# A change to a kernel

A Trainium2 kernel in raw Bass. Each change is traced through the code before it is run; then its result is given, and at the end why.

## The inputs

From the reference program:

~~~python
D_MODEL = 1024
BATCH = 1
SEQ = 1024
DEPTH = 1
D_MIX = D_MODEL
D_REC = D_MIX // 2
N_REC_BLOCKS = 8
REC_BLOCK = D_REC // N_REC_BLOCKS
CONV_WIDTH = 4
RGLRU_C = 8.0
D_ATT = D_MIX - D_REC
HEAD_DIM = 64
N_HEADS = D_ATT // HEAD_DIM
Q_BLOCK = 128
D_IN_PROJ = 2 * D_REC + 3 * D_ATT + N_HEADS
N_EXPERTS = 32
TOP_K = 4
D_EXPERT = D_MODEL
SWIGLU_LIMIT = 7.0
SWIGLU_ALPHA = 1.702
EXPERT_BLOCK = 128
EPS = 1e-6
kernel_name = "hybrid_rglru_fox_moe_layer"
_drawn_inputs = setup_inputs
def setup_inputs(seed: int = 0) -> dict:
    key = jax.random.key(seed)
    ks = jax.random.split(key, 24)
    f32 = jnp.float32
    L = DEPTH
    def nrm(k, shape, scale):
        return jax.random.normal(k, shape, f32) * scale
    a0 = jax.random.uniform(ks[9], (L, D_REC), f32, 0.9, 0.999)
    sig = a0 ** (1.0 / RGLRU_C)
    rg_lambda = jnp.log(sig) - jnp.log1p(-sig)
    return {
        "x": nrm(ks[0], (BATCH, SEQ, D_MODEL), 1.0),
        "ln1_w": 1.0 + nrm(ks[1], (L, D_MODEL), 0.02),
        "w_in": nrm(ks[2], (L, D_MODEL, D_IN_PROJ), D_MODEL ** -0.5),
        "conv_w": nrm(ks[3], (L, CONV_WIDTH, D_REC), CONV_WIDTH ** -0.5),
        "conv_b": nrm(ks[4], (L, D_REC), 0.02),
        "w_rg_a": nrm(ks[5], (L, N_REC_BLOCKS, REC_BLOCK, REC_BLOCK), REC_BLOCK ** -0.5),
        "b_rg_a": nrm(ks[6], (L, D_REC), 0.02),
        "w_rg_i": nrm(ks[7], (L, N_REC_BLOCKS, REC_BLOCK, REC_BLOCK), REC_BLOCK ** -0.5),
        "b_rg_i": nrm(ks[8], (L, D_REC), 0.02),
        "rg_lambda": rg_lambda,
        "b_forget": jax.random.uniform(ks[10], (L, N_HEADS), f32, 1.0, 4.0),
        "q_norm_w": 1.0 + nrm(ks[11], (L, HEAD_DIM), 0.02),
        "k_norm_w": 1.0 + nrm(ks[12], (L, HEAD_DIM), 0.02),
        "rec_out_norm_w": 1.0 + nrm(ks[13], (L, D_REC), 0.02),
        "attn_out_norm_w": 1.0 + nrm(ks[14], (L, D_ATT), 0.02),
        "w_out": nrm(ks[15], (L, D_MIX, D_MODEL), D_MIX ** -0.5),
        "ln2_w": 1.0 + nrm(ks[16], (L, D_MODEL), 0.02),
        "w_router": nrm(ks[17], (L, D_MODEL, N_EXPERTS), D_MODEL ** -0.5),
        "b_router": nrm(ks[18], (L, N_EXPERTS), 0.01),
        "w_gate_up": nrm(ks[19], (L, N_EXPERTS, D_MODEL, 2 * D_EXPERT), D_MODEL ** -0.5),
        "b_gate_up": nrm(ks[20], (L, N_EXPERTS, 2 * D_EXPERT), 0.02),
        "w_down": nrm(ks[21], (L, N_EXPERTS, D_EXPERT, D_MODEL), D_EXPERT ** -0.5),
        "b_down": nrm(ks[22], (L, N_EXPERTS, D_MODEL), 0.02),
    }
def setup_inputs(seed=0):
    import zlib
    import numpy as np
    out = dict(_drawn_inputs(seed))
    spreads = {}
    factors = {'b_rg_a': 4.714,
     'b_rg_i': 4.983,
     'q_norm_w': 2.759,
     'k_norm_w': 2.759,
     'b_gate_up': 6.825,
     'b_down': 7.832}
    for name, (base, spread) in spreads.items():
        noise = np.random.default_rng([zlib.crc32(name.encode()), seed]).standard_normal(out[name].shape)
        drawn = base * np.exp(spread * noise) if base else spread * noise
        out[name] = __import__('jax').numpy.asarray(drawn.astype(out[name].dtype))
    for name, factor in factors.items():
        out[name] = (out[name] * factor).astype(out[name].dtype)
    return out
~~~

## The kernel

This version passes the check below. Parts that the changes do not touch are left out, as marked.

~~~python
from contextlib import ExitStack
import concourse.bass as bass
from concourse import mybir
P = 128
D = 1024
S = 1024
T = S // P
KT = D // P
DR = 512
CT = DR // P
H, HD = 8, 64
TAPS = 4
E_, TOPK = 32, 4
CHUNK = 256
# ... lines 15 to 20 stand in the diff
EPS = 1e-6
LIMIT, ALPHA = 7.0, 1.702
F32, F32R, BF16, F16, I32, U32 = (mybir.dt.float32, mybir.dt.float32r, mybir.dt.bfloat16, mybir.dt.float16,
                                  mybir.dt.int32, mybir.dt.uint32)
ACT = mybir.ActivationFunctionType
ALU = mybir.AluOpType
AX = mybir.AxisListType
KIB = 1024
# ... lines 29 to 32 left out
        self.eng, self.sem, self.n = eng, sem, 0
# ... lines 34 to 37 left out
def stage_a(nc, m, a):
    with ExitStack() as ctx:
        def at(name, shape, dt, off):
            return nc.alloc_sbuf_tensor_at("A_" + name, shape, dt, offset=m.base + off)
        def sem(name):
            m.done_sems.append(nc.alloc_semaphore(name="A_" + name))
            return m.done_sems[-1]
        def psum(name, shape):
            return ctx.enter_context(nc.psum_tensor("A_" + name, shape, F32))
# ... lines 47 to 51 left out
        w_hi = [at(f"w_hi{i}", [P, KT, P], F32R, o + 4 * KIB * (3 + i)) for i in range(2)]
        w_lo = [at(f"w_lo{i}", [P, KT, P], F32R, o + 4 * KIB * (5 + i)) for i in range(2)]
# ... lines 54 to 102 left out
        w_in_s = [sem(f"w_in{i}") for i in range(3)]
# ... lines 104 to 113 left out
        tables, hi_s, mid_s, rest_s, rs_mm = (sem(n) for n in ("tables", "hi_s", "mid_s", "rest_s", "rs_mm"))
# ... lines 115 to 144 left out
        def _(pool):
# ... lines 146 to 171 left out
            for c in range(CT):
                for half in range(2):
                    lo, hi = half * HD, (half + 1) * HD
                    pool.dma_start(wa[lo:hi, c, :], a.w_rg_a[0, 2 * c + half]).then_inc(wblk_in, 16)
                    pool.dma_start(wi[lo:hi, c, :], a.w_rg_i[0, 2 * c + half]).then_inc(wblk_in, 16)
# ... lines 177 to 191 left out
        def _(act):
            step = Chain(act, act_step)
            def split_hi(n):
                act.wait_ge(w_in_s[n % 3], 16 * (n // 3 + 1))
                if n < 16:
                    if n >= 2:
                        act.wait_ge(proj_s, n - 1)
                    act.activation(w_hi[n % 2][:], w_st[n % 3][:], ACT.Copy).then_inc(whi_s, 1)
                else:
                    if n == 16:
                        act.wait_ge(rec_s, CT)
                    act.activation(v_hi[:, :, (n - 16) * P:(n - 15) * P], w_st[n % 3][:], ACT.Copy).then_inc(whi_s, 1)
            def squares(t):
# ... lines 205 to 207 left out
                act.activation(rscale[:], x_rows[:, t, :], ACT.Square, accum_out=ss[:, t:t + 1]).then_inc(squared, 1)
# ... lines 209 to 211 left out
            def h_part(g):
                half, k = g // KT, g % KT
                act.wait_ge(turned, g + 1)
                act.activation(h_hi[:, k, half * 512:(half + 1) * 512], p_g[g % 2][:, g // 2 % 2, :], ACT.Copy,
                               scale=ln1[:, k:k + 1]).then_inc(h_hi_s, 1)
# ... lines 217 to 233 left out
            def recur(c):
# ... lines 235 to 237 left out
                act.activation(rgate[:], p_g[0][:].rearrange("p a b -> p (a b)"), ACT.Sigmoid,
                               bias=b_a[:, c:c + 1]).then_inc(sig_s, 1)
                for b in range(2):
                    r, o_ = slice(b * HD, (b + 1) * HD), (b + 1) % 2 * HD
                    ins = act.activation(igate[r, :], p_g[1][o_:o_ + HD].rearrange("p a b -> p (a b)"), ACT.Sigmoid,
                                         bias=b_i[r, c:c + 1])
# ... lines 244 to 247 left out
                act.activation(rgate[:], rgate[:], ACT.Tanh, scale=decay_pos[:, c:c + 1]).then_inc(tanh_s, 1)
# ... lines 249 to 251 left out
            for n in range(16):
# ... lines 253 to 256 left out
                if n < 8 and n % 2 == 0:
# ... lines 258 to 260 left out
                    act.activation(u_pad[:, TAPS - 1:TAPS - 1 + S], pin, ACT.Copy).then_inc(u_s, 1)
                    if n == 0:
# ... lines 263 to 267 left out
                        act.activation(zexp[:, 0:CT], zabs[:, 0:CT], ACT.Exp, scale=-1.0).then_inc(lam_exp, 1)
# ... lines 269 to 276 left out
                else:
# ... lines 278 to 280 left out
                    act.activation(m.qk[:, j, :], pin, ACT.Copy).then_inc(qk_s, 1)
# ... lines 282 to 292 left out
                    if j == 1:
                        act.wait_ge(lam_abs, 2)
                        act.activation(zexp, zabs, ACT.Exp, scale=-1.0).then_inc(lam_exp, 1)
# ... lines 296 to 322 left out
        def _(dve):
            step = Chain(dve, dve_step)
            def split_lo(n):
                dve.wait_ge(whi_s, n + 1)
                hi = w_hi[n % 2][:] if n < 16 else v_hi[:, :, (n - 16) * P:(n - 15) * P]
                lo = w_lo[n % 2][:] if n < 16 else v_lo[:, :, (n - 16) * P:(n - 15) * P]
                dve.tensor_tensor(lo, w_st[n % 3][:], f32(hi), ALU.subtract).then_inc(wlo_s, 1)
# ... lines 330 to 475 left out
        def _(pe):
# ... lines 477 to 534 left out
            def gates(c):
# ... lines 536 to 541 left out
                for half in range(2):
                    for g, w in enumerate((wa, wi)):
                        for b in range(2):
                            r, o_ = slice(b * HD, (b + 1) * HD), (b + g) % 2 * HD
# ... lines 546 to 590 left out
            for t in range(T):
                if t >= 4:
                    pe.wait_ge(v_act, t - 3)
                for k in range(KT):
                    r = slice(t * P, (t + 1) * P)
                    o_ = p_in[(t // 2) % 2][:, t % 2, :]
# ... lines 597 to 603 left out
def stage_b(nc, m, a):
    with ExitStack() as ctx:
        def at(name, shape, dt, off):
            return nc.alloc_sbuf_tensor_at("B_" + name, shape, dt, offset=m.base + off)
        def sem(name):
            return ctx.enter_context(nc.semaphore("B_" + name))
        c_key = at("c_key", [P, H, S], F32, 0)
        wide = [at(f"wide{i}", [P, S], F32, (48 + 4 * i) * KIB) for i in range(3)]
# ... lines 612 to 620 left out
        p_t = ctx.enter_context(nc.psum_tensor("B_p_t", [P, S], F32))
        p_o = [ctx.enter_context(nc.psum_tensor(f"B_p_o{i}", [P, DR], F32)) for i in range(2)]
# ... lines 623 to 631 left out
        blocks = [(T - 1 - q, q) for q in range(T // 2)]
# ... lines 633 to 668 left out
        def _(pe):
# ... lines 670 to 679 left out
            def score_pair(n):
# ... lines 681 to 693 left out
                for e in range(2):
                    pe.matmul(p_s[e][:, L - P:L], m.ident_b[:], m.mask_b[:], start=False, stop=True,
                              skip_group_check=True).then_inc(score_mm, 1)
# ... lines 697 to 718 left out
            def weigh(u, side):
# ... lines 720 to 726 left out
                for b in range(i + 1):
                    for e in range(2):
                        ins = pe.matmul(p_o[0][e * HD:(e + 1) * HD, o:o + P], m.v[:, b, (h + e) * HD:(h + e + 1) * HD],
                                        turned_of(n + e)[:, b * P:(b + 1) * P], start=b == 0, stop=b == i,
                                        skip_group_check=True)
# ... lines 732 to 769 left out
        def _(act):
# ... lines 771 to 775 left out
            def exps(n):
                L = P * (where(n)[0] + 1)
                act.wait_ge(neg_s, n + 1)
                act.activation(tile_of(n)[:, 0:L], tile_of(n)[:, 0:L], ACT.Exp, bias=neg_top[:, n:n + 1],
                               accum_out=m.row_sum[:, n:n + 1]).then_inc(exp_s, 1)
# ... lines 781 to 827 left out
        def _(dve):
# ... lines 829 to 834 left out
            def subtract(n):
# ... lines 836 to 845 left out
                dve.tensor_tensor_reduce(out=tile_of(n)[:, 0:L], in0=p_s[n % 2][:, 0:L], in1=c_key[:, h, 0:L],
                                         scale=1.0, scalar=-3.0e38, op0=ALU.subtract, op1=ALU.max,
                                         accum_out=top[:, n:n + 1]).then_inc(score_s, 1)
# ... lines 849 to 910 left out
def stage_c(nc, m, a):
    with ExitStack() as ctx:
        def at(name, shape, dt, off):
            return nc.alloc_sbuf_tensor_at("C_" + name, shape, dt, offset=m.base + off)
        def sem(name):
            return ctx.enter_context(nc.semaphore("C_" + name))
# ... lines 917 to 931 left out
        p_o = [ctx.enter_context(nc.psum_tensor(f"C_p_o{i}", [P, D], F32)) for i in range(2)]
# ... lines 933 to 989 left out
        def _(act):
# ... lines 991 to 1004 left out
            for t in range(T):
# ... lines 1006 to 1019 left out
                act.activation(h2t[t % 2][:, 4:8, :].rearrange("p k n -> p (k n)"), p_m[1][:], ACT.Copy).then_inc(h2t_s, 1)
        @block.vector
        def _(dve):
            step = Chain(dve, dve_step)
            for c in range(CT):
                dve.wait_ge(mix_hi_s, c + 1)
                dve.tensor_tensor(mix_lo[:, c, :], m.rec[:, c, :], f32(mix_hi[:, c, :]), ALU.subtract).then_inc(mix_lo_s, 1)
            for half in range(2):
# ... lines 1028 to 1032 left out
                if half == 0:
                    for i in range(2):
                        k = KT - 2 + i
                        dve.wait_ge(wo_hi_s, i + 1)
                        dve.tensor_tensor(m.wo_lo[:, k, :], wo_raw[:, k, :], f32(m.wo_hi[:, k, :]),
                                          ALU.subtract).then_inc(wo_lo_s, 1)
                for c in range(CT):
                    dve.wait_ge(mix_hi_s, CT + 4 * half + c + 1)
                    dve.tensor_tensor(mix_lo[:, CT + c, r], m.att[:, c, r], f32(mix_hi[:, CT + c, r]),
                                      ALU.subtract).then_inc(mix_lo_s, 1)
# ... lines 1043 to 1074 left out
        def _(pe):
            def part(t, ks):
                r = slice(t * P, (t + 1) * P)
                for half in range(2):
                    w = slice(half * 512, (half + 1) * 512)
                    for k in ks:
                        if t == 0 and k < CT:
                            pe.wait_ge(mix_lo_s, k + 1)
                        o_ = p_o[t % 2][:, w]
# ... lines 1084 to 1140 left out
def stage_d(nc, m, a):
# ... lines 1142 to 1144 left out
    TK = T * TOPK
    NG = TK // GROUP
    UP = 2.0 ** 15
    with ExitStack() as ctx:
        place = [16 * NSLOT * KIB]
        gaps = [(112 * KIB, 124 * KIB), (144 * KIB, 152 * KIB)]
        def at(name, shape, dt):
            n = 2 if dt == F16 else 4
            for s_ in shape[1:]:
                n *= s_
            off = place[0]
            for lo, hi in gaps:
                if off < hi and off + n > lo:
                    off = hi
            place[0] = off + -(-n // 64) * 64
            assert place[0] <= 186 * KIB - 8 * KIB or off >= 181 * KIB or place[0] <= 180 * KIB
            return nc.alloc_sbuf_tensor_at("D_" + name, shape, dt, offset=m.base + off)
        def sem(name):
            return ctx.enter_context(nc.semaphore("D_" + name))
# ... lines 1164 to 1168 left out
        kind, share, upto, start = (at(n, [P, NV, E_], F32) for n in ("kind", "share", "upto", "start"))
# ... lines 1170 to 1199 left out
        def _(sp):
# ... lines 1201 to 1204 left out
            for q in range(NSLOT):
                sp.dma_start(m.w_st[q][:], weights_of(a, e, q)).then_inc(m.w_in[q], 16)
# ... lines 1207 to 1219 left out
        def _(act):
# ... lines 1221 to 1223 left out
            act.activation(m.bias[:], p_b[:, 0:24, :].rearrange("p j e -> p e j"), ACT.Copy).then_inc(bias_s, 1)
        @block.vector
        def _(dve):
            step = Chain(dve, dve_step)
            dve.tensor_tensor(ex[:], m.top8[:, :, 0:TOPK], m.top8[:, :, 0:1].to_broadcast([P, T, TOPK]),
                              ALU.subtract).then_inc(gap_s, 1)
# ... lines 1230 to 1293 left out
            step(dve.tensor_tensor(ex_lo[:], ex_q, ex_hi[:], ALU.subtract))
            for g in range(NG):
                dve.tensor_tensor(val_gate[:, g, 0], one_hi[:, g], spread(ex_hi[:], SLOTB), ALU.mult)
                dve.tensor_tensor(val_gate[:, g, 1], one_hi[:, g], spread(ex_lo[:], SLOTB), ALU.mult).then_inc(gate_s, 1)
# ... lines 1298 to 1303 stand in the diff
                                          op0=ALU.mult, op1=ALU.add))
        @block.tensor
        def _(pe):
            for t in range(T):
# ... lines 1308 to 1333 left out
NSLOT = 6
# ... lines 1335 to 1338 left out
    else:
        src = a.w_down[0][bass.ds(e, 1), :, (q - 4) * n:(q - 3) * n]
    return src.rearrange("o (k p) n -> p (o k) n", p=P)
# ... lines 1342 to 1347 stand in the diff
    NC = 12
    NG = 8
    CW = 256
    RI = 4
    NP = 4
    FREE = 2
    def slot(c):
        return (c // 4) * 2 + c % 2 if c < NG else 4 + (c - NG) // 2
    def part(c):
        return (c // 2) % 2 if c < NG else c % 2
    with ExitStack() as ctx:
        def at(name, shape, dt, off):
            return nc.alloc_sbuf_tensor_at(tag + "_" + name, shape, dt, offset=m.base + off)
        def sem(name):
            return ctx.enter_context(nc.semaphore(tag + "_" + name))
        w_st = m.w_st if fast else [at(f"w_st{i}", [P, KT, 2 * CW], F32, 16 * KIB * i) for i in range(NSLOT)]
        o = 16 * NSLOT
        if fast:
            w_hi = [at(f"w_hi{i}", [P, KT, CW], F16, (o + 4 * i) * KIB) for i in range(RI)]
            w_lo = [at(f"w_lo{i}", [P, KT, CW], F16, (o + 4 * (RI + i)) * KIB) for i in range(RI)]
        o += 8 * RI
        if fast:
            x_hi, x_lo = (at(n, [P, KT, CHUNK], F16, (o + 4 * i) * KIB) for i, n in enumerate(("x_hi", "x_lo")))
        else:
# ... lines 1372 to 1377 stand in the diff
        gate, sig, up = ([at(f"{n}{i}", [P, 2, CHUNK], F32, (168 + 4 * q + 2 * i) * KIB) for i in range(2)]
                         for q, n in enumerate(("gate", "sig", "up")))
        bias = at("bias", [P, 24], F32, 180 * KIB)
# ... lines 1381 to 1387 stand in the diff
        ln2 = at("ln2", [P, KT], F32, 180 * KIB + 576)
        ln2_peak = at("ln2_peak", [P, 1], F32, 180 * KIB + 640)
        p_g, p_u, p_d, p_t = ([ctx.enter_context(nc.psum_tensor(f"{tag}_{n}{i}", [P, 2, 256], F32)) for i in range(2)]
                              for n in ("p_g", "p_u", "p_d", "p_t"))
        w_in = m.w_in if fast else [sem(f"w_in{i}") for i in range(NSLOT)]
        hi_s, lo_s, gu_mm, d_mm = sem("hi_s"), sem("lo_s"), sem("gu_mm"), sem("d_mm")
        gate_s, up_s, yt_s, y_rows_s = sem("gate_s"), sem("up_s"), sem("yt_s"), sem("y_rows_s")
        sig_s, prod_s, a_s = sem("sig_s"), sem("prod_s"), sem("a_s")
        x_mm, x_hi_s, x_lo_s, y_mm = sem("x_mm"), sem("x_hi_s"), sem("x_lo_s"), sem("y_mm")
        gathered, scattered = m.gathered if fast else sem("gathered"), sem("scattered")
        bias_s, gates_s, idx_s = sem("bias_s"), sem("gates_s"), sem("idx_s")
        restored = sem("restored")
        cleared, gone_s, warm_s = sem("cleared"), sem("gone_s"), sem("warm_s")
# ... lines 1401 to 1412 stand in the diff
                    body(i, CHUNK)
                return
            lo = 0
            for v, w in enumerate(WIDTHS):
                hi = eng.value_load(m.bounds[0:1, v:v + 1], min_val=0, max_val=ITEMS - 1)
                with eng.If(hi > lo):
                    with eng.Fori(lo, hi) as i:
                        body(i, w)
                    eng.nop()
                lo = hi
        def expert(eng, i):
            return eng.value_load(m.items[0:1, bass.ds(i, 1)], min_val=0, max_val=E_ - 1)
# ... lines 1425 to 1434 left out
        def _(sp):
            def load(e, q):
                sp.dma_start(w_st[q][:], weights_of(a, e, q)).then_inc(w_in[q], 16)
            if fast:
                sp.dma_start(ln2[:], a.ln2_w[0].rearrange("(p k) -> p k", k=KT)).then_inc(ln2_in, 16)
            n_items = count(sp)
            def run():
                if fast:
                    e1 = expert(sp, 1)
                    sp.wait_ge(lo_s, 3)
                    load(e1, 0)
                    sp.wait_ge(lo_s, 4)
                    load(e1, 1)
                else:
# ... lines 1449 to 1474 stand in the diff
                sp.sem_inc(gone_s, 1)
            if_any(sp, n_items, run)
        @block.gpsimd
        def _(pool):
            def gather(i, k):
                pool.tensor_copy(idx_in[:], m.rows_in[:, bass.ds(i * NB, NB)]).then_inc(idx_s, 1)
                pool.wait_ge(idx_s, k)
                pool.sem_inc(gone_s, 1)
# ... lines 1483 to 1486 left out
            def send(i):
                pool.wait_ge(y_rows_s, FREE + NP * i + 2)
                pool.sem_inc(gone_s, 1)
# ... lines 1490 to 1493 left out
            n_items = count(pool)
            def run():
# ... lines 1496 to 1498 left out
                if fast:
                    pool.sem_inc(cleared, 1)
                    pool.sem_inc(idx_s, 1)
                    pool.sem_inc(gone_s, 1)
# ... lines 1503 to 1512 left out
                pool.memset(y_t[:], 0.0).then_inc(yt_s, FREE)
                pool.wait_ge(yt_s, FREE)
                pool.memset(y_rows[:], 0.0).then_inc(y_rows_s, FREE)
                pool.wait_ge(y_rows_s, FREE)
                pool.sem_inc(gate_s, FREE)
                pool.sem_inc(up_s, FREE)
                pool.wait_ge(x_mm, NP)
                pool.wait_ge(gathered, 16 * NB)
                gather(1, 2)
                def body(i, w):
                    send(i)
                    pool.tensor_copy(gates[:], m.gates[:, bass.ds(i * NB, NB)]).then_inc(gates_s, 1)
                    pool.wait_ge(x_mm, NP * (i + 2))
# ... lines 1526 to 1530 left out
                by_class(pool, n_items, body)
                send(n_items)
                pool.wait_ge(gathered, 16 * NB * (n_items + 2))
                pool.wait_ge(scattered, 16 * NB * (n_items + 1))
                pool.sem_inc(gone_s, 1)
            if_any(pool, n_items, run)
# ... lines 1537 to 1543 stand in the diff
                n = min(w - b * P, P)
                act.activation((x_hi if fast else x_f)[:, k0:k0 + 4, b * P:b * P + n],
                               p_t[g % 2][:].rearrange("p a (b n) -> p (a b) n", n=P)[:, :, 0:n], ACT.Copy, scale=SX
                               ).then_inc(x_hi_s, x_step(w))
            def y_part(i, j, nb):
                act.wait_ge(y_mm, NP * i + (j + 2) % NP + 1)
# ... lines 1550 to 1552 left out
                for b in range(nb):
                    ins = act.activation(y_rows[:, b, j * CW:(j + 1) * CW], p_t[j % 2][:, b, :], ACT.Copy,
                                         scale=gates[:, b:b + 1])
                ins.then_inc(y_rows_s, 1)
            n_items = count(act)
            def run():
                for g in range(NP):
                    x_part(0, g, CHUNK)
                    if fast and g == 1:
                        act.wait_ge(w_in[slot(0)], 16)
                        split_hi(0)
                if fast:
                    for c in range(1, RI):
                        act.wait_ge(w_in[slot(c)], 16)
                        split_hi(c)
                def body(i, w):
                    def sigmoid(j):
                        act.wait_ge(gate_s, FREE + NP * i + j + 1)
                        act.activation(sig[j % 2][:, :, 0:w], gate[j % 2][:, :, 0:w], ACT.Sigmoid, scale=ALPHA / S1
                                       ).then_inc(sig_s, 1)
                    def y_bias(j):
# ... lines 1574 to 1593 stand in the diff
                        x_part(i + 1, g, w)
                    for j in range(NP):
# ... lines 1596 to 1601 stand in the diff
            if_any(act, n_items, run)
        @block.vector
# ... lines 1604 to 1622 stand in the diff
                dve.wait_ge(x_hi_s, NP * i + x_step(w) * (g + 1))
                b = g // 2
                n = min(w - b * P, P)
                for h in range(2):
                    q = 4 * (g % 2) + 2 * h
                    r = (slice(None), slice(q, q + 2), slice(b * P, b * P + n))
                    ins = dve.scalar_tensor_tensor(out=x_lo[r], in0=p_t[g % 2][:, h, :].rearrange("p (b n) -> p b n", n=P)[:, :, 0:n],
                                                   scalar=SX, in1=x_hi[r], op0=ALU.mult, op1=ALU.subtract)
                ins.then_inc(x_lo_s, x_step(w))
            n_items = count(dve)
            def run():
# ... lines 1634 to 1639 stand in the diff
                        split_lo(c + 1, c, True)
                def body(i, w):
                    e = expert(dve, i)
                    dve.wait_ge(yt_s, FREE + NP * i)
                    of_expert = m.bias[:, bass.ds(e, 1), :].rearrange("p o j -> p (o j)")
                    dve.tensor_scalar(bias[:, 0:8], of_expert[:, 0:8], S1, None, ALU.mult)
                    dve.tensor_scalar(bias[:, 8:16], of_expert[:, 8:16], 1.0, S1, ALU.add, ALU.mult)
                    dve.tensor_copy(bias[:, 16:24], of_expert[:, 16:24]).then_inc(bias_s, 1)
                    def clip_gate(j):
                        if j == 0:
                            dve.wait_ge(bias_s, i + 1)
                        dve.wait_ge(gu_mm, NG * i + 2 * j + 1)
# ... lines 1652 to 1655 left out
                    def gate_times_sig(j):
                        dve.wait_ge(sig_s, NP * i + j + 1)
                        dve.tensor_tensor(gate[j % 2][:, :, 0:w], gate[j % 2][:, :, 0:w], sig[j % 2][:, :, 0:w],
                                          ALU.mult).then_inc(prod_s, 1)
                    def clip_up(j):
                        dve.wait_ge(gu_mm, NG * i + 2 * j + 2)
                        for h in range(2):
                            ins = dve.tensor_scalar(up[j % 2][:, h, 0:w], p_u[j % 2][:, h, 0:w],
                                                    bias[:, 8 + 2 * j + h:9 + 2 * j + h], S1 * (LIMIT + 1.0),
                                                    ALU.add, ALU.min)
                        ins.then_inc(up_s, 1)
                    def product(j):
                        dve.wait_ge(prod_s, NP * i + j + 1)
# ... lines 1669 to 1677 stand in the diff
                            clip_gate(j)
# ... lines 1679 to 1694 stand in the diff
                        ins.then_inc(judge_s, 1)
                        dve.wait_ge(judge_s, k)
                    dve.wait_ge(fold_s, 2 * (n_items + 1))
                    dve.wait_ge(ln2_in, 16)
                    judge(dve.tensor_scalar(total_all[:], total_all[:], 0.0, 0.0, ALU.mult, ALU.is_equal), 1)
                    judge(dve.tensor_reduce(out_of[:, 1:2], peak_min[:], AX.X, ALU.min), 2)
                    judge(dve.tensor_reduce(ln2_peak[:], ln2[:], AX.X, ALU.max, apply_absolute_value=True), 3)
# ... lines 1702 to 1708 stand in the diff
                    judge(dve.tensor_scalar(ln2_peak[0:1, :], p_g[0][0:1, 0, 0:1], 0.5, None, ALU.is_gt), 9)
                    judge(dve.tensor_tensor(m.n_redo[:], ln2_peak[0:1, :], m.n_items[:], ALU.mult), 10)
            if_any(dve, n_items, run)
        @block.tensor
        def _(pe):
            def turn_rows(i, g, w, free):
                if g == 0:
                    pe.wait_ge(gathered, 16 * NB * (i + 1))
                free()
                for q in range(4):
                    k = 4 * (g % 2) + q
                    ins = pe.transpose(p_t[g % 2][:, q // 2, (q % 2) * P:(q % 2 + 1) * P],
                                       rows[:, g // 2, k * P:(k + 1) * P], m.ident[:])
                ins.then_inc(x_mm, x_step(w))
            def turn_y(i, j, w):
                nb = blocks(w)
                if j < 2:
                    pe.wait_ge(yt_s, FREE + NP * i + j + 1)
                    pe.wait_ge(x_out_s, NP * (i + 1) + x_step(w) * (2 * nb - 1 + j))
                else:
                    pe.wait_ge(yt_s, FREE + NP * i + j - 3)
                    pe.wait_ge(y_rows_s, FREE + NP * i + j - 3)
                for b in range(nb):
                    for h in range(2):
                        ins = pe.transpose(p_t[j % 2][:, b, h * P:(h + 1) * P],
                                           y_t[:, 2 * j + h, b * P:(b + 1) * P], m.ident[:])
                ins.then_inc(y_mm, 1)
            n_items = count(pe)
            def run():
                for g in range(NP):
                    turn_rows(0, g, CHUNK, lambda: pe.wait_ge(x_out_s, g - 1) if g >= 2 else None)
                if fast:
                    for _ in range(12):
# ... lines 1742 to 1759 stand in the diff
                                ins = pe.matmul(banks[:, h, 0:w], staged(c)[:, k, h * P:(h + 1) * P], x[:, k, 0:w],
                                                start=h == 0 and k == 0, stop=k == KT - 1, skip_group_check=True)
                        if k1 == KT:
                            ins.then_inc(gu_mm if c < NG else d_mm, 1)
                    pe.wait_ge(x_out_s, NP * (i + 1))
                    for c in range(NG):
                        j = c // 2
                        pe.wait_ge(gate_s if c % 2 == 0 else up_s, NP * i + j + 1)
# ... lines 1768 to 1774 stand in the diff
                        if c < 2:
# ... lines 1776 to 1804 stand in the diff
                if fast:
                    pe.wait_ge(bad_s, 1)
                    pe.matmul(p_g[0][0:1, 0, 0:1], ln2_peak[:], ln2_peak[:], start=True, stop=True).then_inc(bad_mm, 1)
            if_any(pe, n_items, run)
class Memory:
    pass
def build(nc, a, stages="ABCDEF"):
# ... lines 1812 to 1814 left out
    def at(name, shape, dt, off):
        return nc.alloc_sbuf_tensor_at(name, shape, dt, offset=m.base + off)
# ... lines 1817 to 1834 left out
    NI = ITEMS + 1
    o = 188 * KIB
    m.bias = at("bias", [P, E_, 24], F32, o)
    m.rows_in = at("rows_in", [P, NB * NI], U32, o + 3 * KIB)
    m.rows_out = at("rows_out", [P, NB * NI], U32, o + 3 * KIB + 512)
    m.gates = at("gates", [P, NB * NI], F32, o + 4 * KIB)
    m.items = at("items", [1, NI + 1], I32, o + 4 * KIB + 512)
# ... lines 1842 to 1847 stand in the diff
        for s_ in shape[1:]:
            n *= s_
        off = place[0]
        place[0] += -(-n // 64) * 64
# ... lines 1852 to 1880 left out
    with ExitStack() as ctx:
        m.w_st = [at(f"E_w_st{q}", [P, KT, 512], F32, 16 * KIB * q) for q in range(NSLOT)]
        m.w_in = [ctx.enter_context(nc.semaphore(f"E_w_in{q}")) for q in range(NSLOT)]
# ... lines 1884 to 1907 left out
~~~

## The check

Each version is built for the chip and then run in the instruction-level simulator with its race detector on. The run must end, and the outputs must be finite and agree with the reference within bounds. A version can fail by a data race, a semaphore race, a deadlock, NaN or inf, wrong values, a read of memory that it has not written, or a refusal by the build. The simulator fills memory that was never written with NaN and refuses most reads of bytes that still belong to an earlier tile. The race detector takes semaphore waits and drains, with what follows from them, as order. Queue order serves between TensorE's matmuls and transposes, except in the row-tile case below; on another engine it does not order a compute instruction's write after an earlier compute instruction's read, whatever the distance. It also counts as data races, when nothing orders them, two engines on one PSUM bank and 32-partition quadrant, reads included; two matmuls from different row tiles of one tiling mode into one bank and quadrant; and two Pool instructions in which different Q7 cores both read or both write the same 16 partitions, the cores being counted from each operand's start partition. A wait on an engine's compute instruction covers its earlier compute instructions. Most reads of SBUF or PSUM bytes last written under another tensor's name are refused, padding included.

## Change 1, to the kernel above

~~~diff
--- before.py
+++ after.py
@@ -15,6 +15,7 @@
 NB = CHUNK // P
 WIDTHS = (256, 192, 184, 176, 168, 160, 152, 144, 136, 128, 112, 96)
 NV = len(WIDTHS)
+HALVES = 144
 GROUP = 8
 FINE = 8
 ITEMS = E_ + TOPK * S // CHUNK
@@ -1298,6 +1299,9 @@
             step(dve.tensor_tensor(sums_f[:], ids_f[:], m.spare[:].rearrange("p a b -> p (a b)"), ALU.min))
             step(dve.tensor_copy(m.rows_out[:], sums_f[:]))
             step(dve.tensor_copy(m.bounds[:], upto[0:1, :, E_ - 1]))
+            last_wide = WIDTHS.index(HALVES)
+            step(dve.scalar_tensor_tensor(out=m.n_wide[:], in0=upto[0:1, NV - 1, E_ - 1:E_], scalar=-1.0,
+                                          in1=upto[0:1, last_wide, E_ - 1:E_], op0=ALU.add, op1=ALU.min))
             dve.wait_ge(gate_mm, 1)
             step(dve.tensor_scalar(low_part[:], p_gate[:, 1, :], 1.0 / UP, None, ALU.mult))
             step(dve.scalar_tensor_tensor(out=m.gates[:], in0=p_gate[:, 0, :], scalar=1.0 / UP, in1=low_part[:],
@@ -1342,6 +1346,7 @@
 def stage_e(nc, m, a, fast):
     SW, SX = (2.0 ** 8, 2.0 ** 4) if fast else (1.0, 2.0 ** 12)
     S1 = SW * SX
+    SA = 2.0 ** 10
     LOW = 2.0 ** -2
     LN_LOW, LN_HIGH = 2.0 ** -6, 100.0
     tag = "E" if fast else "G"
@@ -1372,6 +1377,8 @@
             x_f = at("x_f", [P, KT, CHUNK], F32, o * KIB)
         o += 8
         a_f = at("a_f", [P, KT, CHUNK], F32, o * KIB)
+        if fast:
+            a_hi, a_lo = (at(n, [P, KT, CHUNK], F16, (o + 4 * i) * KIB) for i, n in enumerate(("a_hi", "a_lo")))
         rows = at("rows", [P, NB, D], F32, 144 * KIB)
         y_t = at("y_t", [P, KT, CHUNK], F32, 152 * KIB)
         y_rows = at("y_rows", [P, NB, D], F32, 160 * KIB)
@@ -1381,7 +1388,7 @@
         gates = at("gates", [P, NB], F32, 180 * KIB + 128)
         idx_in = at("idx_in", [P, NB], U32, 180 * KIB + 192)
         idx_out = at("idx_out", [P, NB], U32, 180 * KIB + 256)
-        total, total_all, peak, peak_min = (at(n, [P, NG], F32, 181 * KIB + 64 * i)
+        total, total_all, peak, peak_min = (at(n, [P, NC], F32, 181 * KIB + 64 * i)
                                             for i, n in enumerate(("total", "total_all", "peak", "peak_min")))
         warm = at("warm", [P, 1], F32, 180 * KIB + 704)
         out_of = at("out_of", [P, 4], F32, 180 * KIB + 512)
@@ -1401,12 +1408,16 @@
         peak_s, fold_s, ln2_in, judge_s, bad_s, bad_mm = (sem(n) for n in (
             "peak_s", "fold_s", "ln2_in", "judge_s", "bad_s", "bad_mm"))
         x_out_s = x_lo_s if fast else x_hi_s
+        down_hi_s, down_lo_s, down_peak_s, act_s, act_hi_s = (sem(n) for n in (
+            "down_hi_s", "down_lo_s", "down_peak_s", "act_s", "act_hi_s"))
         def staged(c):
             return w_st[slot(c)][:, :, part(c) * CW:(part(c) + 1) * CW]
         def blocks(w):
             return -(-w // P)
         def x_step(w):
             return NP // (2 * blocks(w))
+        def halves(w):
+            return fast and w >= HALVES
         def by_class(eng, n_items, body):
             if not fast:
                 with eng.Fori(0, n_items) as i:
@@ -1449,26 +1460,48 @@
                     e0 = expert(sp, 0)
                     for q in range(NSLOT):
                         load(e0, q)
-                with sp.Fori(0, n_items - 1) as i:
-                    e_next = expert(sp, i + 1)
-                    if fast:
-                        e_later = expert(sp, i + 2)
-                        sp.wait_ge(lo_s, NG * i + 7)
-                        load(e_next, 2)
-                        sp.wait_ge(lo_s, NG * i + 8)
-                        load(e_next, 3)
-                        sp.wait_ge(lo_s, NG * i + NG + 3)
-                        load(e_later, 0)
-                        sp.wait_ge(lo_s, NG * i + NG + 4)
-                        load(e_later, 1)
-                    else:
+                def load_up(i, e_next):
+                    sp.wait_ge(lo_s, NG * i + 7)
+                    load(e_next, 2)
+                    sp.wait_ge(lo_s, NG * i + 8)
+                    load(e_next, 3)
+                def load_later(i):
+                    e_later = expert(sp, i + 2)
+                    sp.wait_ge(lo_s, NG * i + NG + 3)
+                    load(e_later, 0)
+                    sp.wait_ge(lo_s, NG * i + NG + 4)
+                    load(e_later, 1)
+                def load_down(i, e_next):
+                    sp.wait_ge(down_lo_s, NP * i + 2)
+                    load(e_next, 4)
+                    sp.wait_ge(down_lo_s, NP * i + 4)
+                    load(e_next, 5)
+                if fast:
+                    n_wide = sp.value_load(m.n_wide[0:1, 0:1], min_val=0, max_val=ITEMS - 1)
+                    with sp.If(n_wide > 0):
+                        with sp.Fori(0, n_wide) as i:
+                            e_next = expert(sp, i + 1)
+                            load_up(i, e_next)
+                            load_down(i, e_next)
+                            load_later(i)
+                        sp.nop()
+                    with sp.If(n_items - 1 > n_wide):
+                        with sp.Fori(n_wide, n_items - 1) as i:
+                            e_next = expert(sp, i + 1)
+                            load_up(i, e_next)
+                            load_later(i)
+                            load_down(i, e_next)
+                        sp.nop()
+                else:
+                    with sp.Fori(0, n_items - 1) as i:
+                        e_next = expert(sp, i + 1)
                         for q, c in enumerate((2, 3, 6, 7)):
                             sp.wait_ge(gu_mm, NG * i + c + 1)
                             load(e_next, q)
-                    sp.wait_ge(d_mm, NP * i + 2)
-                    load(e_next, 4)
-                    sp.wait_ge(d_mm, NP * i + 4)
-                    load(e_next, 5)
+                        sp.wait_ge(d_mm, NP * i + 2)
+                        load(e_next, 4)
+                        sp.wait_ge(d_mm, NP * i + 4)
+                        load(e_next, 5)
                 once, ahead = sp.snap(16 * n_items), sp.snap(16 * n_items + 16)
                 for q in range(NSLOT):
                     sp.wait_ge(w_in[q], ahead if fast and q < 2 else once)
@@ -1537,7 +1570,7 @@
         @block.scalar
         def _(act):
             def split_hi(c):
-                act.activation(w_hi[c % RI][:], staged(c % NG), ACT.Copy, scale=SW).then_inc(hi_s, 1)
+                act.activation(w_hi[c % RI][:], staged(c), ACT.Copy, scale=SW).then_inc(hi_s if c < NG else down_hi_s, 1)
             def x_part(i, g, w):
                 act.wait_ge(x_mm, NP * i + x_step(w) * (g + 1))
                 k0, b = 4 * (g % 2), g // 2
@@ -1574,20 +1607,35 @@
                         if j == 0:
                             act.wait_ge(bias_s, i + 1)
                         act.wait_ge(d_mm, NP * i + j + 1)
+                        if fast and not halves(w) and j % 2 == 1:
+                            act.sem_inc(down_lo_s, 2)
                         for h in range(2):
                             ins = act.activation(y_t[:, 2 * j + h, 0:w], p_d[j % 2][:, h, 0:w], ACT.Identity,
-                                                 bias=bias[:, 16 + 2 * j + h:17 + 2 * j + h], scale=1.0 / S1 / S1)
+                                                 bias=bias[:, 16 + 2 * j + h:17 + 2 * j + h],
+                                                 scale=1.0 / SW / SA if halves(w) else 1.0 / S1 / S1)
                         ins.then_inc(yt_s, 1)
+                    def activated_hi(j):
+                        act.wait_ge(act_s, NP * i + j + 1)
+                        act.activation(a_hi[:, 2 * j:2 * j + 2, 0:w], up[j % 2][:, :, 0:w], ACT.Copy, scale=SA / S1 / S1
+                                       ).then_inc(act_hi_s, 1)
+                    def next_hi(c):
+                        act.wait_ge(w_in[slot(c)], 16 * (i + 2))
+                        split_hi(c)
                     act.wait_ge(warm_s, i + 1)
                     act.activation(warm[:], warm[:], ACT.Sigmoid).then_inc(warm_s, 1)
                     for c in range(NG):
                         if c % 2 == 1:
                             sigmoid(c // 2)
                         act.wait_ge(gu_mm, NG * i + c + 1)
-                        if fast:
+                        if halves(w):
+                            act.wait_ge(w_in[slot(c + RI)], 16 * (i + 1))
+                            split_hi(c + RI)
+                            if c % 2 == 1:
+                                activated_hi(c // 2)
+                        elif fast:
                             cc = c + RI
                             act.wait_ge(w_in[slot(cc % NG)], 16 * (i + cc // NG + 1))
-                            split_hi(cc)
+                            split_hi(cc % NG)
                         if c < 2:
                             y_part(i, 2 + c, NB)
                     for g in range(2 * blocks(w)):
@@ -1596,6 +1644,8 @@
                         y_bias(j)
                         if j >= 2:
                             y_part(i, j - 2, blocks(w))
+                        if halves(w):
+                            next_hi(j)
                 by_class(act, n_items, body)
                 y_part(n_items, 2, NB)
                 y_part(n_items, 3, NB)
@@ -1604,19 +1654,20 @@
         def _(dve):
             def split_lo(k, c, first=False):
                 def largest():
-                    dve.tensor_reduce(peak[:, c % NG:c % NG + 1], w_hi[c % RI][:, :, 0:8], AX.XY, ALU.max,
-                                      apply_absolute_value=True).then_inc(peak_s, 1)
-                dve.wait_ge(hi_s, k)
+                    dve.tensor_reduce(peak[:, c:c + 1], w_hi[c % RI][:, :, 0:8], AX.XY, ALU.max,
+                                      apply_absolute_value=True).then_inc(peak_s if c < NG else down_peak_s, 1)
+                dve.wait_ge(hi_s if c < NG else down_hi_s, k)
                 if first:
                     largest()
-                dve.scalar_tensor_tensor(out=w_lo[c % RI][:], in0=staged(c % NG), scalar=SW, in1=w_hi[c % RI][:],
+                dve.scalar_tensor_tensor(out=w_lo[c % RI][:], in0=staged(c), scalar=SW, in1=w_hi[c % RI][:],
                                          op0=ALU.mult, op1=ALU.subtract,
-                                         accum_out=total[:, c % NG:c % NG + 1]).then_inc(lo_s, 1)
+                                         accum_out=total[:, c:c + 1]).then_inc(lo_s if c < NG else down_lo_s, 1)
                 if not first:
                     largest()
-            def fold(k):
+            def fold(k, wide):
                 dve.wait_ge(fold_s, 2 * k)
                 dve.wait_ge(peak_s, NG * k)
+                dve.wait_ge(down_peak_s, NP * (k + 1) if wide else NP)
                 dve.tensor_tensor(total_all[:], total_all[:], total[:], ALU.add).then_inc(fold_s, 1)
                 dve.tensor_tensor(peak_min[:], peak_min[:], peak[:], ALU.min).then_inc(fold_s, 1)
             def x_part(i, g, w):
@@ -1634,6 +1685,8 @@
                 if fast:
                     dve.memset(total_all[:], 0.0).then_inc(fold_s, 1)
                     dve.memset(peak_min[:], 1.0).then_inc(fold_s, 1)
+                    dve.memset(total[:, NG:NC], 0.0).then_inc(down_peak_s, 2)
+                    dve.memset(peak[:, NG:NC], 1.0).then_inc(down_peak_s, 2)
                     for g in range(NP):
                         x_part(0, g, CHUNK)
                     for c in range(RI):
@@ -1669,9 +1722,15 @@
                         dve.wait_ge(up_s, FREE + NP * i + j + 1)
                         if j == 0:
                             dve.wait_ge(d_mm, NP * i)
-                        dve.scalar_tensor_tensor(out=a_f[:, 2 * j:2 * j + 2, 0:w], in0=up[j % 2][:, :, 0:w],
+                        dve.scalar_tensor_tensor(out=up[j % 2][:, :, 0:w] if halves(w) else a_f[:, 2 * j:2 * j + 2, 0:w],
+                                                 in0=up[j % 2][:, :, 0:w],
                                                  scalar=S1 * (1.0 - LIMIT), in1=gate[j % 2][:, :, 0:w],
-                                                 op0=ALU.max, op1=ALU.mult).then_inc(a_s, 1)
+                                                 op0=ALU.max, op1=ALU.mult).then_inc(act_s if halves(w) else a_s, 1)
+                    def activated_lo(j):
+                        dve.wait_ge(act_hi_s, NP * i + j + 1)
+                        dve.scalar_tensor_tensor(out=a_lo[:, 2 * j:2 * j + 2, 0:w], in0=up[j % 2][:, :, 0:w],
+                                                 scalar=SA / S1 / S1, in1=a_hi[:, 2 * j:2 * j + 2, 0:w],
+                                                 op0=ALU.mult, op1=ALU.subtract).then_inc(a_s, 1)
                     for c in range(NG):
                         j = c // 2
                         if c % 2 == 0:
@@ -1679,16 +1738,27 @@
                         else:
                             clip_up(j)
                             product(j)
-                        if fast:
+                        if halves(w):
+                            cc = c + RI
+                            split_lo(NG * i + cc + 1 if cc < NG else NP * i + cc - NG + 1, cc)
+                            if c % 2 == 1:
+                                activated_lo(j)
+                        elif fast:
                             if c == NG - RI:
-                                fold(i + 1)
+                                fold(i + 1, False)
                                 dve.wait_ge(fold_s, 2 * (i + 2))
-                            split_lo(NG * i + c + RI + 1, c + RI)
+                            split_lo(NG * i + c + RI + 1, (c + RI) % NG)
                         if c % 2 == 0:
                             gate_times_sig(j)
+                    if halves(w):
+                        fold(i + 1, True)
+                        dve.wait_ge(fold_s, 2 * (i + 2))
                     if fast:
                         for g in range(2 * blocks(w)):
                             x_part(i + 1, g, w)
+                    if halves(w):
+                        for c in range(RI):
+                            split_lo(NG * (i + 1) + c + 1, c)
                 by_class(dve, n_items, body)
                 if fast:
                     def judge(ins, k):
@@ -1702,7 +1772,7 @@
                     judge(dve.tensor_scalar(out_of[:, 2:3], ln2_peak[:], LN_HIGH, None, ALU.is_gt), 4)
                     judge(dve.tensor_scalar(out_of[:, 3:4], ln2_peak[:], LN_LOW, None, ALU.is_lt), 5)
                     judge(dve.tensor_reduce(out_of[:, 0:1], total_all[:], AX.X, ALU.add), 6)
-                    judge(dve.tensor_scalar(out_of[:, 0:1], out_of[:, 0:1], NG - 0.5, None, ALU.is_lt), 7)
+                    judge(dve.tensor_scalar(out_of[:, 0:1], out_of[:, 0:1], NC - 0.5, None, ALU.is_lt), 7)
                     judge(dve.tensor_scalar(out_of[:, 1:2], out_of[:, 1:2], LOW, None, ALU.is_lt), 8)
                     dve.tensor_reduce(ln2_peak[:], out_of[:], AX.X, ALU.add).then_inc(bad_s, 1)
                     dve.wait_ge(bad_mm, 1)
@@ -1742,18 +1812,19 @@
                         pe.matmul(p_u[1][:].rearrange("p a n -> p (a n)"), m.ident_b[:],
                                   m.ident_b[:].unsqueeze(1).to_broadcast([P, 4, P]), start=True, stop=True)
                 def body(i, w):
-                    def split_chunk(c, banks):
+                    def split_chunk(c, banks, hi, lo, k0=0, k1=KT):
                         for h in range(2):
-                            for k in range(KT):
+                            for k in range(k0, k1):
                                 o_ = banks[:, h, 0:w]
                                 wh = w_hi[c % RI][:, k, h * P:(h + 1) * P]
                                 wl = w_lo[c % RI][:, k, h * P:(h + 1) * P]
-                                pe.matmul(o_, wh, x_hi[:, k, 0:w], start=h == 0 and k == 0, stop=False,
+                                pe.matmul(o_, wh, hi[:, k, 0:w], start=h == 0 and k == 0, stop=False,
                                           skip_group_check=True)
-                                pe.matmul(o_, wh, x_lo[:, k, 0:w], start=False, stop=False, skip_group_check=True)
-                                ins = pe.matmul(o_, wl, x_hi[:, k, 0:w], start=False, stop=k == KT - 1,
+                                pe.matmul(o_, wh, lo[:, k, 0:w], start=False, stop=False, skip_group_check=True)
+                                ins = pe.matmul(o_, wl, hi[:, k, 0:w], start=False, stop=k == KT - 1,
                                                 skip_group_check=True)
-                        ins.then_inc(gu_mm, 1)
+                        if k1 == KT:
+                            ins.then_inc(gu_mm if c < NG else d_mm, 1)
                     def whole_chunk(c, banks, x, k0=0, k1=KT):
                         for h in range(2):
                             for k in range(k0, k1):
@@ -1768,7 +1839,7 @@
                         banks = (p_g if c % 2 == 0 else p_u)[j % 2]
                         if fast:
                             pe.wait_ge(lo_s, NG * i + c + 1)
-                            split_chunk(c, banks)
+                            split_chunk(c, banks, x_hi, x_lo)
                         else:
                             pe.wait_ge(w_in[slot(c)], 16 * (i + 1))
                             whole_chunk(c, banks, x_f)
@@ -1776,29 +1847,31 @@
                             turn_y(i, 2 + c, CHUNK)
                     for g in range(2):
                         turn_rows(i + 1, g, w, lambda: pe.wait_ge(y_rows_s, FREE + NP * i + 1 + g))
-                    for j in range(4):
-                        c = NG + j
-                        if j < 2:
-                            pe.wait_ge(w_in[slot(c)], 16 * (i + 1))
-                            pe.wait_ge(yt_s, NP * i + j + 1)
-                        if j == 0:
-                            pe.wait_ge(a_s, NP * i + 3)
-                            whole_chunk(c, p_d[0], a_f, 0, 6)
-                            pe.wait_ge(w_in[slot(c + 1)], 16 * (i + 1))
-                            pe.wait_ge(yt_s, NP * i + 2)
-                            whole_chunk(c + 1, p_d[1], a_f, 0, 6)
-                            pe.wait_ge(a_s, NP * i + 4)
-                            whole_chunk(c, p_d[0], a_f, 6, KT)
-                            for g in range(2, 2 * blocks(w)):
-                                turn_rows(i + 1, g, w, lambda: pe.wait_ge(x_out_s, NP * (i + 1) + g - 1))
-                        elif j == 1:
-                            whole_chunk(c, p_d[1], a_f, 6, KT)
+                    def down(j, k0=0, k1=KT):
+                        if halves(w):
+                            split_chunk(NG + j, p_d[j % 2], a_hi, a_lo, k0, k1)
                         else:
-                            pe.wait_ge(w_in[slot(c)], 16 * (i + 1))
-                            pe.wait_ge(yt_s, NP * i + j + 1)
-                            whole_chunk(c, p_d[j % 2], a_f)
-                        if j >= 2:
-                            turn_y(i, j - 2, w)
+                            whole_chunk(NG + j, p_d[j % 2], a_f, k0, k1)
+                    def down_lo_sy(j):
+                        if halves(w):
+                            pe.wait_ge(down_lo_s, NP * i + j + 1)
+                        else:
+                            pe.wait_ge(w_in[slot(NG + j)], 16 * (i + 1))
+                        pe.wait_ge(yt_s, NP * i + j + 1)
+                    down_lo_sy(0)
+                    pe.wait_ge(a_s, NP * i + 3)
+                    down(0, 0, 6)
+                    down_lo_sy(1)
+                    down(1, 0, 6)
+                    pe.wait_ge(a_s, NP * i + 4)
+                    down(0, 6, KT)
+                    for g in range(2, 2 * blocks(w)):
+                        turn_rows(i + 1, g, w, lambda: pe.wait_ge(x_out_s, NP * (i + 1) + g - 1))
+                    down(1, 6, KT)
+                    for j in range(2, NP):
+                        down_lo_sy(j)
+                        down(j)
+                        turn_y(i, j - 2, w)
                 by_class(pe, n_items, body)
                 turn_y(n_items, 2, CHUNK)
                 turn_y(n_items, 3, CHUNK)
@@ -1842,6 +1915,7 @@
     m.bounds = at("bounds", [1, NV], I32, o + 5 * KIB)
     m.n_items = m.bounds[:, NV - 1:NV]
     m.n_redo = at("n_redo", [1, 1], I32, o + 5 * KIB + 64)
+    m.n_wide = at("n_wide", [1, 1], I32, o + 5 * KIB + 128)
     place = [112 * KIB]
     def table(name, shape, dt):
         n = {F32: 4, U32: 4, BF16: 2, F16: 2}[dt]
~~~

### Trace

1. Hunks in order:
 - `HALVES = 144`.
 - Stage D writes `m.n_wide` from `upto`.
 - Stage E adds `SA`, and `a_hi`/`a_lo` (F16, 4 KiB each) over `a_f` (8 KiB).
 - `total`..`peak_min` grow to 12 columns.
 - New semaphores: `down_hi_s`, `down_lo_s`, `down_peak_s`, `act_s`, `act_hi_s`.
 - SP loads split into wide and narrow loops.
 - ACT: `split_hi` also for chunks 8..11, plus `activated_hi`, `next_hi` and a `sem_inc(down_lo_s, 2)`.
 - DVE: `split_lo` by chunk, `fold(k, wide)`, product in place in `up`, `activated_lo`, and four `split_lo` calls moved behind `x_part`.
 - Judge threshold becomes NC.
 - PE: `split_chunk` also for down, with `down` and `down_lo_sy`.
 - `m.n_wide` is placed at o + 5 KiB + 128.

2. `n_wide` = min(upto[last] - 1, upto[index of 144]). WIDTHS descends, so wide items come first and SP's first loop covers exactly the wide ones that have a successor. `m.bounds` takes 48 bytes and `n_redo` sits at +64, so +128 is clear of both. 12 columns x 4 = 48 bytes fit the 64-byte pitch.

3. Name overlay `a_f` / `a_hi`+`a_lo`: does a narrow item read bytes named otherwise? The narrow product writes all eight k of `a_f[.., 0:w]` before PE reads the same range. A wide item fully writes `a_hi` and `a_lo` over 0:w. For overwriting, product(0) waits `d_mm >= NP * i`, and `activated_hi` follows through `act_s`. Closed.

4. `up[j%2]`: clip_up(j+2) overwrites what ACT's activated_hi(j) and DVE's activated_lo(j) read. ACT's read is covered by `act_hi_s`, which activated_lo(j) awaits. For DVE's own read, clip_gate(j+1) comes later and increments `gate_s`, ACT's sigmoid(j+1) waits on it, and gate_times_sig(j+1) waits on `sig_s` before clip_up(j+2). Ordered.

5. Counts, item 0 wide.
 - `hi_s`: 4 in the prologue, 8 after cc = 4..7, 12 after `next_hi(0..3)`. DVE waits NG*(0+1)+c+1 = 9..12.
 - `down_hi_s`: 4 per item, with waits NP*i+1..4.
 - `peak_s` at fold(1, True) is 8, and `down_peak_s` is 4 from the memsets plus 4, against NP*2 = 8.
 - A later narrow fold at c = 4 finds `peak_s` at NG*(i+1), since the carried four plus four more give 8 per item.
 - `a_s` and `act_s`: 4 per wide item, with no narrow item before.
 All agree.

6. `down_lo_s` has two incrementers: DVE in wide items, ACT's `sem_inc` in narrow ones. The first ACT increment follows `d_mm` of that narrow item, and PE's `down_lo_sy` in the preceding wide item awaited DVE's four. PE waits on this semaphore only in wide items, and SP's NP*i+2 and +4 match both sources. Closed.

7. Deadlock? SP in wide item i does load_up (lo_s 8i+7, 8i+8), load_down (down_lo_s 4i+2, 4i+4), then load_later (lo_s 8i+11, 8i+12). The last counts need next_hi(2) and next_hi(3) on slots 0 and 1, loaded for item i+1 by the previous load_later or the initial e1 loads. ACT reaches next_hi after x_part and `d_mm`. PE's down needs `a_s`, `down_lo_s` and `yt_s`. DVE waits for `hi_s` only after x_part. No cycle appears. In the last wide item slots 0 and 1 are still loaded ahead, so `next_hi` is served.

8. `w_hi` reuse inside a wide item. split_hi(8..11) overwrites slots 0..3 after `gu_mm` of chunks 4..7. largest(4) was issued in DVE iteration 0, and ACT at c = 4 has passed sigmoid(1), whose `gate_s` came from clip_gate(1) in iteration 2. next_hi(j) overwrites after `d_mm`; PE awaited `a_s` NP*i+4 before the final part of down(0), and the increment behind that value comes after largest(11). Covered.

9. `w_hi` reuse across items. The moved calls `for c in range(RI): split_lo(NG * (i + 1) + c + 1, c)` have `first` False, so DVE issues lo(0), which increments `lo_s` to 8(i+1)+1, and only then `largest()`, reading `w_hi[0][:, :, 0:8]`. In item i+1 ACT at c = 0 waits `gu_mm >= NG*(i+1)+1` and `w_in[slot(4)]`, then `split_hi(4)` writes `w_hi[0]`. Question: what orders largest(0) before that write?

10. PE's chunk 0 of item i+1 waits:
 - `x_out_s` (= `x_lo_s`) NP*(i+2), incremented by x_part, which now stands before the four split_lo calls;
 - `gate_s` NP*(i+1)+1, a clip of the previous item;
 - `lo_s` NG*(i+1)+1, reached by lo(0), ahead of largest(0).
 None covers largest(0).
 ACT's own waits up to c = 0 do not help. Its `warm_s` wait follows its own increments in the printed lines. Sigmoid(0), which would bring in clip_gate(0), comes only at c = 1. The `bias_s` wait sits in y_bias, later. `w_in[2]` for item i+1 was loaded after lo_s 8i+7 and 8i+8 only. Nobody waits on `peak_s` but DVE.

11. The old order did cover it. The next item's chunks 0..3 were split in iterations 4..7, and x_part followed, so `x_lo_s` NP*(i+2) carried every largest(). The narrow branch still does so. The prologue, where the split_lo calls come after x_part, passes `True` to put largest() first. The moved calls have the prologue's position without its flag.

12. Slots 1..3: at c = 1 ACT passes sigmoid(0), whose clip_gate(0) follows all four largest() calls. Only slot 0 is exposed. PE's 48 matmuls lie between in time, but nothing in the semaphores orders the read.

13. Does it occur? 4096 assignments over 32 experts average 128, so an expert at 144 or more is very likely, with an item after it. Whether that follower is wide or narrow, ACT's c = 0 writes `w_hi[0]` after the same `gu_mm` wait.

14. Weighing: counts, names and loads close. The unordered pair is DVE's tensor_reduce read of `w_hi[0]` against ACT's write of `w_hi[0]` in the item after a wide one. The forecast is a data race report. The remaining doubt is an ordering in left-out lines, or a detector that misses the pair.

Verdict before the run: it fails with a data race (chance of passing: 12 in 100).

### Result

The version failed with a data race.

~~~text
RaceCondition: Single-core race (core 0)
WRITE(E_w_hi0_5826) without proper synchronization with prior op READ(E_w_hi0_5826) which is DVE instruction #732, but this WRITE is only synchronized with DVE instructions through #731.
Prior Instruction I-9557 : DVE TensorReduce out=[dt.float32@E_peak_5854_set:[[12, 128], [1, 1]]] in=[dt.float16@E_w_hi0_5826_set:[[2048, 128], [256, 8], [1, 8]]] op=AluOpType.max axis=AxisListType.XY apply_absolute_value=True  update:S[E_peak_s]++1
Current Instruction I-7516 : ACT Activation wait:S[E_w_in2]>=R[Activation_tmp_7513] out=[dt.float16@E_w_hi0_5826_set:[[2048, 128], [1, 2048]]] in=[dt.float32@E_w_st2_5349_set:[[4096, 128], [512, 8], [1, 256]], 0, 256, 0] func=ActivationFunctionType.Copy  update:S[E_hi_s]++1
~~~

## Trying a fix

Steps 9 to 11 already found it: DVE #732, the TensorReduce that raises `E_peak_s`, is largest(0) of the moved calls; #731 is lo(0), and ACT's write of `w_hi0` behind `E_w_in2` is `split_hi(4)`. Passing `True` puts each largest() before its `lo_s` increment.

~~~diff
--- before.py
+++ after.py
@@ -1759,5 +1759,5 @@
                     if halves(w):
                         for c in range(RI):
-                            split_lo(NG * (i + 1) + c + 1, c)
+                            split_lo(NG * (i + 1) + c + 1, c, True)
                 by_class(dve, n_items, body)
                 if fast:
~~~

PE's `lo_s` wait for chunk 0 now covers largest(0), and ACT's `gu_mm` wait carries that order to `split_hi(4)`. No count changes. The folds still wait on a largest() that follows its lo: chunk 7 or 11, never one of the four reordered calls; `fold_s` still guards `peak` and `total`. The risk left is a second fault hidden behind the first, likely one resting on left-out lines. Chance of passing: 87 in 100.

The patched version passed the check.

The run confirms that the reordered call closes the reported pair and that no second fault shows in the check; the patched version was not run on a chip. The patch cures the fault and takes back no part of the change. In the item after a wide one, each of PE's chunks 0 to 3 now starts only after its own reduce. For chunks 1 to 3 the overwrite did not need the flag, since sigmoid(0) already ordered it; no run tested the flag on chunk 0 alone.

## Why change 1 failed

The deciding rule is that a wait on an engine's compute instruction covers its earlier compute instructions and no later one. It comes from the check's statement and from the message. Before the change, the next item's `x_part` stood behind the splits, so PE's `pe.wait_ge(x_out_s, NP * (i + 1))` covered every `largest()`.

The Trainium skill's architecture overview calls unsynchronised access a real hazard. On a chip, 48 matmuls lie between, so corruption of the peak value is possible but unlikely (not run).

The trace in hindsight. The forecast was right, and for the real cause: steps 9 to 11 decided it, and the patched version bears them out. Two details are false. Step 7 says "DVE waits for `hi_s` only after x_part", but `split_lo` of chunks 4..7 waits on it at NG*i+5..8, before `x_part`. Step 10 says `w_in[2]` was loaded "after lo_s 8i+7 and 8i+8 only", but `load(e_next, 2)` waits for 8i+7 and 8i+8 gates slot 3. Neither alters the finding. Step 10 rested in part on left-out lines for `warm_s`. The message settles the doubt of step 14: no unseen line ordered the pair.

To carry over. When instructions are moved behind the one whose semaphore used to cover them, check whether each read issued after the increments that are still awaited is ordered in some other way before its buffer is overwritten.
